# A change to a kernel

A Trainium2 kernel in raw Bass. Each change is traced through the code before it is run; then its result is given, and at the end why.

## The inputs

From the reference program:

~~~python
D_MODEL = 1024
BATCH = 1
SEQ = 256
DEPTH = 1
N_MEM = 256
HEAD_DIM = 64
FOX_HEADS = D_MODEL // HEAD_DIM
FOX_W = FOX_HEADS * HEAD_DIM
SB_HEADS = D_MODEL // HEAD_DIM
SB_W = SB_HEADS * HEAD_DIM
LRU_W = D_MODEL
LRU_BLOCKS = D_MODEL // HEAD_DIM
LRU_BW = LRU_W // LRU_BLOCKS
LRU_CONV = 4
LRU_C = 8.0
MEM_HEADS = 4
MEM_HD = D_MODEL // MEM_HEADS
MEM_W = MEM_HEADS * MEM_HD
N_BRANCH = 4
BRANCH_W = D_MODEL
D_FF = ((8 * D_MODEL // 3 + 255) // 256) * 256
FFN_CONV = 3
Q_BLOCK = 128
EPS = 1e-6
N_IN = 3 * FOX_W + FOX_HEADS + 2 * LRU_W + 3 * SB_W + MEM_W + N_BRANCH * D_MODEL
DEPTH_2 = 2
GRID_W = 64
CTX_LEN = 256
BRANCH_W_2 = 512
NA_HEADS = 8
NA_DH = BRANCH_W_2 // NA_HEADS
NA_WIN_R = 8
NA_WIN_C = 16
DA_HEADS = 4
DA_DH = 64
DA_VD = 2 * DA_DH
DA_QK = DA_HEADS * 2 * DA_DH
GM_GROUPS = 4
GM_CHUNK = 128
GM_GW = BRANCH_W_2 // GM_GROUPS
N_BRANCH_2 = 3
N_EXPERTS = 16
EC_CAPACITY = 2
EXPERT_FF = 1024
ROPE_THETA = 10000.0
ROPE_AXIS = DA_DH // 2
N_MOD = 6
def setup_inputs(seed=0):
    out = dict(first_inputs(seed))
    for name, value in second_inputs(seed + 1).items():
        if name != "x":
            out[name + "_2"] = value
    return out
def setup_inputs(seed=0):
    import zlib
    import numpy as np
    out = dict(_drawn_inputs(seed))
    spreads = {}
    factors = {'attn_norm_g': 5.416,
     'mem_norm_g': 8.0,
     'fox_q_norm_g': 8.0,
     'fox_k_norm_g': 8.0,
     'lru_conv_b': 4.619,
     'lru_b_a': 21.411,
     'lru_b_x': 8.0,
     'mem_q_norm_g': 8.0,
     'mem_k_norm_g': 8.0,
     'b_gate': 8.0,
     'ffn_norm_g': 4.198,
     'ffn_conv_b': 8.0,
     'g_norm1_2': 3.32,
     'g_norm2_2': 4.277,
     'na_rpb_2': 25.742,
     'da_lam_q1_2': 7.172,
     'da_lam_k1_2': 8.0,
     'da_lam_q2_2': 5.335,
     'da_lam_k2_2': 43.196,
     'da_subln_g_2': 25.078,
     'gm_ln_g_2': 5.86,
     'gm_ln_b_2': 8.0,
     'gm_b_s_2': 3.535}
    for name, (base, spread) in spreads.items():
        noise = np.random.default_rng([zlib.crc32(name.encode()), seed]).standard_normal(out[name].shape)
        drawn = base * np.exp(spread * noise) if base else spread * noise
        out[name] = jnp.asarray(drawn.astype(out[name].dtype))
    for name, factor in factors.items():
        out[name] = (out[name] * factor).astype(out[name].dtype)
    return out
~~~

## The kernel

This version passes the check below. Parts that the changes do not touch are left out, as marked.

~~~python
from contextlib import ExitStack, contextmanager
import numpy as np
import concourse.bass as bass
from concourse import mybir
F32 = mybir.dt.float32
F32R = mybir.dt.float32r
ACT = mybir.ActivationFunctionType
ALU = mybir.AluOpType
AX = mybir.AxisListType
P = 128
D = 1024
DC = D // P
T = 256
# ... lines 14 to 16 left out
FF = 2816
FC = FF // P
LAYERS = 2
BW = 512
BC = BW // P
NA_HEADS = BW // HD
EXPERTS = 16
CAP = 2 * T // EXPERTS
MODC = 6 * DC
GRID = 64
# ... lines 27 to 29 left out
R = 4
PIECE = 1024
WORDS = 2 * PIECE
AHEAD = 3
# ... lines 34 to 41 stand in the diff
                  ("sb_add", 2 * T), ("sb_neg", 2 * T), ("cos", T), ("sin", T), ("before", 2 * T),
                  ("slots", CAP), ("head_sum", DC * 16), ("row_sum", 4 * 16)):
    CONSTS[_name] = (_at, _at + _n)
# ... lines 45 to 55 left out
PAR2 = {}
# ... lines 57 to 59 left out
    PAR2[_name] = (_at, _at + _n)
    _at += _n
N_PAR2 = _at
N_PAR = max(N_PAR1, N_PAR2)
TILE = DC * 512
STREAM_WORDS = (6 + 4 + 6 + 6 + 16 + 2 + FC // 2) * TILE + FC * D \
# ... lines 66 to 71 stand in the diff
        self.p = 0
        self.s = 0
        self.g = 0
        self.i = None
        self.pieces_per = 0
# ... lines 77 to 79 left out
    def base(self, kind):
        return self.rounds.get(kind, 0)
    def add(self, kind, n):
        self.rounds[kind] = self.base(kind) + n
# ... lines 84 to 89 stand in the diff
        v = self.g // NB + k
        return v if self.i is None else v + self.i * self.banks_per
def one(i):
    return slice(i, i + 1) if isinstance(i, int) else bass.ds(i, 1)
def span(i, n):
    return slice(i * n, i * n + n) if isinstance(i, int) else bass.ds(i * n, n)
def build(nc, a, out):
    ctx = ExitStack()
    with ctx:
        sb = lambda name, shape: ctx.enter_context(nc.sbuf_tensor(name, shape, F32))
        sem = lambda name: ctx.enter_context(nc.semaphore(name))
        with ExitStack() as place:
            ring = place.enter_context(nc.sbuf_tensor("ring", [P, R, WORDS], F32))
# ... lines 103 to 106 left out
        A = ctx.enter_context(nc.sbuf_tensor("A", [P, 2, DC, 2 * T], F32R))
        AH, AL = A[:, 0], A[:, 1]
# ... lines 109 to 112 left out
        par = sb("par", [P, N_PAR])
        MOD = sb("MOD", [P, MODC, 2])
        gmod = sb("gmod", [P, DC, 2])
        small = sb("small", [P, 64])
        rowst = sb("rowst", [16, 2 * T])
        ps = ctx.enter_context(nc.psum_tensor("ps", [P, 8, 512], F32))
        def cst(name):
            lo, hi = CONSTS[name]
            return const[:, lo:hi]
        def p1(name, c=0, n=1):
            lo = PAR1[name][0] + c
            return par[:, lo:lo + n]
        def p2(name, c=0, n=1):
            lo = PAR2[name][0] + c
            return par[:, lo:lo + n]
        ident = cst("ident")
        ones = cst("ones")
        def wk(at, *shape):
            n = int(np.prod(shape))
            v = WK[:, at:at + n]
            if len(shape) == 1:
                return v
            names = "abcd"[:len(shape)]
            return v.rearrange(f"p ({' '.join(names)}) -> p {' '.join(names)}",
                               **{x: s for x, s in zip(names[1:], shape[1:])})
        def f32(x):
            return x.bitcast(F32)
        landed = [sem(f"landed{s}") for s in range(R)]
        hi_done = [sem(f"hi_done{j}") for j in range(4)]
        lo_done = [sem(f"lo_done{j}") for j in range(4)]
        piece_used = [sem(f"piece_used{j}") for j in range(4)]
        bank_full = [sem(f"bank_full{b}") for b in range(NB)]
        bank_free = [sem(f"bank_free{b}") for b in range(NB)]
# ... lines 146 to 152 left out
        pool_step = sem("pool_step")
# ... lines 154 to 168 left out
        sb_incl = sem("sb_incl")
        sb_logw = sem("sb_logw")
        sb_w = sem("sb_w")
        norm_sq = sem("norm_sq")
        norm_sd = sem("norm_sd")
        norm_r = sem("norm_r")
        x_hi = sem("x_hi")
# ... lines 176 to 188 stand in the diff
        lru_xc = sem("lru_xc")
        lru_ri = sem("lru_ri")
# ... lines 191 to 199 left out
        silu_c = sem("silu_c")
        split_c = sem("split_c")
# ... lines 202 to 206 left out
        aff_exp = sem("aff_exp")
        affinities = sem("affinities")
# ... lines 209 to 221 stand in the diff
            def __call__(self, ins):
                ins.then_inc(self.sem, 1)
                self.n += 1
                self.eng.wait_ge(self.sem, self.n if self.i is None else self.n + self.i * self.per)
        @contextmanager
        def loop(eng, cur, n, pieces=0, banks=0, steps=None, steps_per=0):
            assert pieces % (2 * R) == 0 and banks % NB == 0
            p0, g0, ahead = cur.p, cur.g, cur.s - cur.p
# ... lines 230 to 247 left out
        def split_hi(act, cur):
            j, slot, at = cur.s % 4, cur.s // 2 % R, cur.s % 2 * PIECE
            act.wait_ge(landed[slot], cur.piece_use(cur.s, 1, 16, 2 * R))
            if cur.s >= 4:
                act.wait_ge(piece_used[j], cur.piece_use(cur.s))
            nc.scalar.activation(piece_hi[:, j, :], ring[:, slot, at:at + PIECE], ACT.Copy).then_inc(hi_done[j], 1)
# ... lines 254 to 273 stand in the diff
            nc.tensor.matmul(out_, l[0], r[0], start=first, stop=False)
            nc.tensor.matmul(out_, l[0], r[1], start=False, stop=False)
            return nc.tensor.matmul(out_, l[1], r[0], start=False, stop=last)
        def bank_parts(pe, cur, parts, turn=False):
            b = cur.bank()
            if cur.g >= NB:
                pe.wait_ge(bank_free[b], cur.bank_use())
            for rows, at, n, pairs in parts:
                for k, (l, r) in enumerate(pairs):
                    if turn:
                        last = nc.tensor.transpose(ps[0:rows, b, at:at + n], l, r)
                    else:
                        last = nc.tensor.matmul(ps[0:rows, b, at:at + n], l, r,
                                                start=(k == 0), stop=(k == len(pairs) - 1))
            last.then_inc(bank_full[b], 1)
            cur.g += 1
        def read_bank(eng, cur, mine, op, piece=False):
            b = cur.bank()
            if mine:
                eng.wait_ge(bank_full[b], cur.bank_use(1))
                if piece:
                    eng.sem_inc(piece_used[cur.p % 4], 1)
                op(ps[:, b, :]).then_inc(bank_free[b], 1)
            cur.g += 1
            if piece:
                next_piece(eng, cur)
        def skip_fm(eng, cur, banks, kc=DC):
            for j in range(banks):
                read_bank(eng, cur, False, None, piece=(kc == DC or j % 2 == 1))
        def fm_banks(pe, cur, moving, n, banks, kc=DC, ready=None):
            for c in range(banks):
                b = cur.bank()
                if cur.g >= NB:
                    pe.wait_ge(bank_free[b], cur.bank_use())
                for k in range(kc):
                    block = c * kc + k
                    if block % 8 == 0:
                        hi, lo = piece_of(pe, cur)
# ... lines 312 to 314 left out
                    last = three(ps[:, b, 0:n], (hi[:, at], lo[:, at]), moving(k), k == 0, k == kc - 1)
# ... lines 316 to 338 left out
        def copies(eng, who, cur, dst, banks, n, scale=1.0, func=None, tm=False):
# ... lines 340 to 342 left out
                def op(bank, j=j):
                    if who == "act":
                        return nc.scalar.activation(dst(j), bank[:, 0:n], func or ACT.Copy, scale=scale)
                    return nc.vector.tensor_scalar(dst(j), bank[:, 0:n], scale, None, ALU.mult)
# ... lines 347 to 357 left out
        SQ = wk(0, DC, 2 * T)
# ... lines 359 to 361 left out
        def skip_banks(cur, n):
            cur.g += n
# ... lines 364 to 417 left out
            def product(r):
                pe.wait_ge(att_saved, CREDIT + base + r)
                for a, rows, col, pairs in at["pv"](r):
                    if a < len(chunks):
                        pe.wait_ge(att_copied, CREDIT + cbase + r * len(chunks) + a + 1)
                    for j, (l, m) in enumerate(pairs):
                        last = nc.tensor.matmul(ps[rows, 6 + col // 512, col % 512:col % 512 + T], l, m,
                                                start=(j == 0), stop=(j == len(pairs) - 1))
                last.then_inc(att_y, 1)
# ... lines 427 to 467 left out
            def save(r):
                act.wait_ge(att_y, CREDIT + base + r + 1)
                dst, src = at["save"](r)
                nc.scalar.activation(dst, src, ACT.Copy).then_inc(att_saved, 1)
# ... lines 472 to 534 left out
            def save(r):
                return y[:, r, y0:y0 + T], ps[:, 6, 0:T]
            return dict(n=n, nk=nk, diff=diff, bias=bias, qk=qk, pv=pv, save=save)
        YT = wk(6400 + 6144, 4, DC, T)
        QT, KT, VT = wk(6400, DC, T), wk(6400 + 2048, DC, T), wk(6400 + 4096, TT, D)
# ... lines 540 to 554 left out
                def op(bank, c=c):
                    dst = XT[:, c, col0:col0 + n]
                    if who == "act":
                        return nc.scalar.activation(dst, bank[:, 0:n], ACT.Copy)
                    return nc.vector.tensor_copy(dst, bank[:, 0:n])
                read_bank(eng, cur, (who == "act") == (c % 2 == 0), op)
        def main_norm_pe(pe, cur, n, split=True):
# ... lines 562 to 571 left out
        def main_norm_act(act, cur, steps, n, shift=None, split=True):
# ... lines 573 to 593 left out
        def main_norm_dve(dve, cur, steps, n, gain, shift=None, split=True):
# ... lines 595 to 631 left out
        def head_norm_pe(pe, cur, h, between=lambda: None):
# ... lines 633 to 647 left out
        def head_norm_act(act, cur, steps, h, after_squares=lambda: None, between=lambda: None):
# ... lines 649 to 657 left out
        def qk_written(eng, cur, behind=0):
            for g in (cur.g - behind - 2, cur.g - behind - 1):
                eng.wait_ge(bank_free[g % NB], g // NB + 1)
        def head_norm_dve(dve, cur, steps, h, between=lambda: None):
# ... lines 662 to 672 left out
                def op(bank, c=c):
                    for x, _, cols, gain, _ in h["parts"]:
                        ins = nc.vector.scalar_tensor_tensor(x[:, c, :], x[:, c, :], gain(c), bank[:, cols],
                                                             ALU.mult, ALU.mult)
                    return ins
# ... lines 678 to 685 left out
        def qk_pe(pe, cur, kq=0, kk=0, ready=None):
            fm_banks(pe, cur, in_a(kq)(T), T, DC, ready=ready)
            fm_banks(pe, cur, in_a(kk)(T), T, DC)
        def v_pe(pe, cur, kv=0):
            for _ in range(2):
                tm_tile(pe, cur, kv, TT)
        def qk_read(eng, who, cur, q_scale=1.0):
# ... lines 693 to 745 left out
        def sb_pe(pe, cur):
# ... lines 747 to 754 left out
            def sums(r):
                L = SB_L[r % 2]
# ... lines 757 to 836 left out
                def op(bank, c=c):
                    nc.scalar.activation(LR[:, c, :], bank[:, 0:T], ACT.Sigmoid, bias=p1("b_a", c))
                    return nc.scalar.activation(LI[:, c, :], bank[:, T:2 * T], ACT.Sigmoid, bias=p1("b_x", c))
# ... lines 840 to 883 left out
        def merge_loop(eng, cur, branches, kc, one_branch, steps=None, per=0):
# ... lines 885 to 911 left out
                        def op(bank, j=j):
                            b = {} if bias is None else {"bias": bias(i, 4 * h + j)}
                            return nc.scalar.activation(GATE[:, j, 0:n], bank[:, 0:n], ACT.Sigmoid, **b)
# ... lines 915 to 930 left out
                        def op(bank, j=j):
                            steps(nc.vector.tensor_tensor(GATE[:, j, 0:n], GATE[:, j, 0:n], bank[:, 0:n], ALU.mult))
                            m = MIXT[:, 4 * h + j, 0:n]
                            return nc.vector.tensor_tensor(m, m, GATE[:, j, 0:n], ALU.add)
# ... lines 935 to 948 left out
        def out_dve(dve, cur, n, gain=None):
# ... lines 950 to 953 left out
                    def op(bank, c=c):
                        if gain is None:
                            return nc.vector.tensor_tensor(XT[:, c, 0:n], XT[:, c, 0:n], bank[:, 0:n], ALU.add)
                        for st in range(n // T):
                            tok = slice(st * T, (st + 1) * T)
                            ins = nc.vector.scalar_tensor_tensor(XT[:, c, tok], bank[:, tok], gain(c, st),
                                                                 XT[:, c, tok], ALU.mult, ALU.add)
                        return ins
# ... lines 962 to 969 left out
        def up_loop(eng, cur, tile_, steps=None, per=0):
# ... lines 971 to 984 left out
        def up_dve(dve, cur, steps):
# ... lines 986 to 988 left out
            def tile_(n):
                for j in range(2):
                    f = FH[:, one(2 * n + j), :].squeeze(1)
                    def op(bank, j=j):
                        return nc.vector.tensor_copy(FG_RAW[:, j, :], bank[:, 0:T])
                    read_bank(dve, cur, True, op, piece=True)
                for j in range(2):
# ... lines 996 to 1003 left out
                    nc.vector.scalar_tensor_tensor(f[:, 2:T], FG_RAW[:, j, 0:T - 2], par1("ffn_w", 2 * n + j),
                                                   f[:, 2:T], ALU.mult, ALU.add).then_inc(conv_done, 1)
                    g = cur.g + j
                    dve.wait_ge(bank_full[g % NB], cur.bank_use(1 + g // NB - cur.g // NB))
                    dve.sem_inc(piece_used[cur.p % 4], 1)
# ... lines 1009 to 1011 left out
                    def op(bank, f=f):
                        return nc.vector.tensor_tensor(f, f, bank[:, 0:T], ALU.mult)
# ... lines 1014 to 1035 left out
            down_read(act, cur, None)
        def down_dve(dve, cur):
            split_x_dve(dve, cur, [(FH[:, s, :], FHR[:, 0, s, :], FHR[:, 1, s, :]) for s in FGROUPS])
# ... lines 1039 to 1117 stand in the diff
            steps(nc.vector.tensor_scalar(gmod[:, :, :], MOD[:, which * DC:(which + 1) * DC, :], 1.0, None, ALU.add))
            steps(nc.vector.tensor_tensor(gmod[:, :, :], gmod[:, :, :], gb, ALU.mult))
        def proj2_pe(pe, cur, nq, ready=None, between=lambda: None):
# ... lines 1121 to 1124 left out
        def proj2_read(eng, who, cur, nq, between=lambda: None):
# ... lines 1126 to 1145 left out
                    def op(bank, c=c):
                        return nc.vector.tensor_tensor(ROT[:, c, :], bank[:, 0:T], cst("sin"), ALU.mult)
# ... lines 1148 to 1196 left out
        def gmlp_mix_pe(pe, cur, tt, layer):
# ... lines 1198 to 1201 left out
            for m in range(tt):
                g = cur.g - tt
                pe.wait_ge(bank_free[g % NB], g // NB + 1)
                bank_parts(pe, cur, [(P, c * P, P, [(GU[:, m, c * P:(c + 1) * P], ident)]) for c in range(BC)], turn=True)
        def gmlp_mix_dve(dve, cur, steps, tt):
            for m in range(tt):
                def op(bank, m=m):
                    for g in range(4):
                        u = GU[:, m, g * P:(g + 1) * P]
                        ins = nc.vector.scalar_tensor_tensor(u, bank[:, g * P:(g + 1) * P], p2("b_s", g), u,
                                                             ALU.add, ALU.mult)
                    return ins
                read_bank(dve, cur, True, op)
            skip_banks(cur, tt)
        def gmlp_mix_act(act, cur, tt):
            skip_banks(cur, tt)
# ... lines 1218 to 1224 stand in the diff
        PH = wk(18432, 4, EXPERTS * CAP)
# ... lines 1226 to 1235 stand in the diff
            tt = 2 * st
            wr = p2("w_router", 0, DC * 16).rearrange("p (k e) -> p k e", k=DC)
            bank_parts(pe, cur, [(P, m * 16, 16, [(HF[:, k, m * P:(m + 1) * P], wr[:, k, :]) for k in range(DC)])
# ... lines 1239 to 1243 left out
            pe.wait_ge(affinities, cur.base("route") + 1)
            bank_parts(pe, cur, [(16, m * P, P, [(AFF[:, m, :], ident)]) for m in range(tt)], turn=True)
            g = cur.g - 1
            pe.wait_ge(bank_free[g % NB], g // NB + 1)
            for e in range(EXPERTS):
                bank_parts(pe, cur, [(P, 0, st * T, [(sel[:, e, :], AFFT[:, 0:st * T])])])
            pe.wait_ge(onehot, 2 * cur.base("route") + 1)
# ... lines 1251 to 1256 left out
            pe.wait_ge(onehot, 2 * cur.base("route") + 2)
# ... lines 1258 to 1262 left out
        def route_act(act, cur, steps, st):
            tt = 2 * st
            act.wait_ge(aff_logits, cur.base("route") + 1)
# ... lines 1266 to 1272 left out
            for m in range(tt):
                if m == 0:
                    act.wait_ge(bank_free[(cur.g - 1) % NB], (cur.g - 1) // NB + 1)
                nc.scalar.activation(H2_HI[:, m, :], H2[:, m, :], ACT.Copy).then_inc(h2_hi, 1)
# ... lines 1277 to 1283 stand in the diff
                        GT[:, s, 2 * half:2 * half + 2, :], bank.rearrange("p (g t) -> p g t", g=2), ACT.Copy))
            cur.add("route", 1)
        def route_pool(pool, cur, st):
            for m in range(2 * st):
# ... lines 1288 to 1293 stand in the diff
            aux = AUX[:, 0:tt]
            wide = lambda x: x.unsqueeze(2).to_broadcast([P, tt, 16])
            g = cur.g
            dve.wait_ge(bank_full[g % NB], g // NB + 1)
# ... lines 1298 to 1301 left out
            dve.wait_ge(aff_exp, cur.base("route") + 1)
            steps(nc.vector.tensor_reduce(aux, aff, AX.X, ALU.add))
            steps(nc.vector.reciprocal(aux, aux))
            nc.vector.tensor_tensor(aff, aff, wide(aux), ALU.mult).then_inc(affinities, 1)
            dve.wait_ge(affinities, cur.base("route") + 1)
            skip_banks(cur, 2 * tt + 1)
            before = cst("before").rearrange("p (m t) -> p m t", m=2)
            for e in range(EXPERTS):
                if e >= 2:
                    dve.wait_ge(bank_free[(cur.g - 2) % NB], (cur.g - 2) // NB + 1)
                def op(bank, e=e):
                    for s in range(st):
                        for m in range(2):
                            row, av = bank[:, s * T:(s + 1) * T], AFF[:, 2 * s + m, e:e + 1]
# ... lines 1316 to 1324 left out
            dve.wait_ge(bank_free[(cur.g - 1) % NB], (cur.g - 1) // NB + 1)
# ... lines 1326 to 1328 left out
            ph = PH.rearrange("p m (e s) -> p m e s", e=EXPERTS)
            for m in range(tt):
                ins = nc.vector.tensor_tensor(one_hot[:, m], slots, RANKS[:, 0, m, :].unsqueeze(2).to_broadcast([P, EXPERTS, CAP]),
                                              ALU.is_equal)
# ... lines 1333 to 1339 stand in the diff
            for m in range(tt):
                ins = nc.vector.tensor_tensor(ph[:, m], f32(one_hot[:, m]), AFF[:, m, :].unsqueeze(2).to_broadcast([P, EXPERTS, CAP]),
                                              ALU.mult)
# ... lines 1343 to 1481 stand in the diff
                                     for s in range(st)])
        def scatter_dve(dve, cur, st):
            for c in range(DC):
                def op(bank, c=c):
                    for s in range(st):
                        tok = slice(s * T, (s + 1) * T)
                        ins = nc.vector.scalar_tensor_tensor(XT[:, c, tok], bank[:, tok], MOD[:, 5 * DC + c, s:s + 1],
                                                             XT[:, c, tok], ALU.mult, ALU.add)
                    return ins
# ... lines 1491 to 1509 left out
        def _(sp):
            def load(t, j):
                sp.dma_start(ring[:, j, :], a["stream"][one(t)].rearrange("a p w -> (a p) w")).then_inc(landed[j], 16)
# ... lines 1513 to 1518 left out
            with sp.Fori(0, N_SLOTS // R - 1) as i:
                for j in range(R):
                    q = 2 * j + 1
                    sp.wait_ge(piece_used[q % 4], i * 2 + (q // 4 + 1))
# ... lines 1523 to 1796 left out
        def _(pool):
# ... lines 1798 to 1822 left out
            pool.dma_start(par[:, 0:N_PAR2], a["par2"][0]).then_inc(loads, 16)
# ... lines 1824 to 1826 left out
            for layer in range(LAYERS):
# ... lines 1828 to 1846 left out
                barrier(pool, cur)
                barrier(pool, cur)
# ... lines 1849 to 1855 stand in the diff
                if layer < LAYERS - 1:
                    pool.dma_start(par[:, 0:N_PAR2], a["par2"][layer + 1]).then_inc(loads, 16)
# ... lines 1858 to 1864 left out
def _rows(w):
    return w.reshape(-1, P, w.shape[1]).transpose(1, 0, 2)
def _stream(x):
    parts = []
    def put(w):
        parts.append(w.reshape(P, -1))
    def tm(w, lo, hi):
        w = _rows(w)
        for c in range(lo, hi, 512):
            put(w[:, :, c:c + 512])
# ... lines 1875 to 1892 left out
    fm(x["w_out"][0], 0, D)
    for j in range(FC // 2):
        fm(x["w_up"][0], j * 256, (j + 1) * 256)
# ... lines 1896 to 1902 stand in the diff
        for n in range(3):
            for h in range(2):
                lo = 8 * BW + n * D + h * 512
                fm(w, lo, lo + 512)
# ... lines 1907 to 1917 stand in the diff
    for w in parts:
        while w.shape[1]:
# ... lines 1920 to 1923 left out
def _constants():
# ... lines 1925 to 1930 left out
    row = (i[:, None] + P * np.arange(2)[None, :])
# ... lines 1932 to 1938 left out
    place = np.where((f < 32)[:, None], (t // GRID)[None, :], (t % GRID)[None, :]).astype(np.float32)
# ... lines 1940 to 1956 left out
    for name, (lo, hi) in CONSTS.items():
# ... lines 1958 to 1961 left out
def _params(table, values, n):
    par = np.zeros((P, n), np.float32)
    for name, (lo, hi) in table.items():
# ... lines 1965 to 2022 left out
~~~

## The check

Each version is built for the chip and then run in the instruction-level simulator with its race detector on. The run must end, and the outputs must be finite and agree with the reference within bounds. A version can fail by a data race, a semaphore race, a deadlock, NaN or inf, wrong values, a read of memory that it has not written, or a refusal by the build. The simulator fills memory that was never written with NaN and refuses most reads of bytes that still belong to an earlier tile. The race detector takes semaphore waits and drains, with what follows from them, as order. Queue order serves between TensorE's matmuls and transposes, except in the row-tile case below; on another engine it does not order a compute instruction's write after an earlier compute instruction's read, whatever the distance. It also counts as data races, when nothing orders them, two engines on one PSUM bank and 32-partition quadrant, reads included; two matmuls from different row tiles of one tiling mode into one bank and quadrant; and two Pool instructions in which different Q7 cores both read or both write the same 16 partitions, the cores being counted from each operand's start partition. A wait on an engine's compute instruction covers its earlier compute instructions. Most reads of SBUF or PSUM bytes last written under another tensor's name are refused, padding included.

## Change 1, to the kernel above

~~~diff
--- before.py
+++ after.py
@@ -34,8 +34,6 @@
 NB = 8
 CREDIT = 4
 WK_WORDS = 20736
-XS_CHUNK = 3 * 64
-XS_WORDS = DC * XS_CHUNK
 CONSTS = {}
 _at = 0
 for _name, _n in (("ident", P), ("tri", P), ("ones", P), ("swap", P), ("causal", 2 * T),
@@ -66,6 +64,17 @@
     + LAYERS * ((12 + 8) * TILE + 3 * 2 * (TILE + BC * 512) + (2 + 6 * EXPERTS) * TILE)
 N_SLOTS = STREAM_WORDS // WORDS + 2
 assert STREAM_WORDS % WORDS == 0
+ADA_PIECES = 12 * TILE // PIECE
+EXPERT_PIECES = 6 * TILE // PIECE
+PIECES = STREAM_WORDS // PIECE
+LAYER_PIECES = (PIECES - ((6 + 4 + 6 + 6 + 16 + 2 + FC // 2) * TILE + FC * D) // PIECE) // LAYERS
+RAW = np.zeros(PIECES + 64, bool)
+for _l in range(LAYERS):
+    _lo = PIECES - (LAYERS - _l) * LAYER_PIECES
+    RAW[_lo:_lo + ADA_PIECES] = True
+    RAW[_lo + LAYER_PIECES - EXPERTS * EXPERT_PIECES:_lo + LAYER_PIECES] = True
+RAW_BEFORE = np.concatenate([[0], np.cumsum(RAW)])
+assert ADA_PIECES % 8 == 0 and EXPERT_PIECES % 8 == 0
 class Cursor:
     def __init__(self, who):
         self.who = who
@@ -84,6 +93,9 @@
     def piece_use(self, piece, k=0, unit=1, period=4):
         v = unit * (piece // period + k)
         return v if self.i is None else v + self.i * (unit * (self.pieces_per // period))
+    def split_use(self, piece, k=0):
+        v = (piece - int(RAW_BEFORE[piece])) // 4 + k
+        return v if self.i is None else v + self.i * (self.pieces_per // 4)
     def bank(self):
         return self.g % NB
     def bank_use(self, k=0):
@@ -176,13 +188,12 @@
         x_lo = sem("x_lo")
         y_hi = sem("y_hi")
         y_lo = sem("y_lo")
-        moe_staged = sem("moe_staged")
         moe_h = sem("moe_h")
+        moe_g = sem("moe_g")
         moe_silu = sem("moe_silu")
         moe_hid = sem("moe_hid")
         moe_turned = sem("moe_turned")
         moe_copied = sem("moe_copied")
-        moe_split = sem("moe_split")
         moe_y = sem("moe_y")
         moe_saved = [sem(f"moe_saved{h}") for h in range(2)]
         lam_prod = sem("lam_prod")
@@ -209,13 +220,13 @@
         h2_hi = sem("h2_hi")
         h2_lo = sem("h2_lo")
         onehot = sem("onehot")
+        no_context = sem("no_context")
         conv_done = sem("conv_done")
         silu_done = sem("silu_done")
         gate_used = sem("gate_used")
         looped = [att_scores, att_nmax, att_read, att_exp, att_probs, att_turned, att_copied,
                   att_y, att_saved, sb_y, sb_saved, sb_z, sb_abs, sb_ln, sb_l,
-                  sb_incl, sb_logw, sb_w, moe_staged, moe_h, moe_silu, moe_hid, moe_turned, moe_copied,
-                  moe_split, moe_y, *moe_saved]
+                  sb_incl, sb_logw, sb_w]
         class Steps:
             def __init__(self, eng, sem):
                 self.eng, self.sem, self.n, self.i, self.per = eng, sem, 0, None, 0
@@ -254,20 +265,40 @@
             cur.s += 1
         def split_lo(dve, cur):
             j, slot, at = cur.s % 4, cur.s // 2 % R, cur.s % 2 * PIECE
-            dve.wait_ge(hi_done[j], cur.piece_use(cur.s, 1))
+            dve.wait_ge(hi_done[j], cur.split_use(cur.s, 1))
             nc.vector.tensor_tensor(ring_lo[:, slot, at:at + PIECE], ring[:, slot, at:at + PIECE],
                                     f32(piece_hi[:, j, :]), ALU.subtract).then_inc(lo_done[j], 1)
             cur.s += 1
         def next_piece(eng, cur, n=1):
             for _ in range(n):
                 cur.p += 1
+                if RAW[cur.s]:
+                    cur.s += 1
+                    continue
                 if cur.who == "act":
                     split_hi(eng, cur)
                 if cur.who == "dve":
                     split_lo(eng, cur)
+        def raw_piece(pe, cur):
+            slot, at = cur.p // 2 % R, cur.p % 2 * PIECE
+            assert RAW[cur.p]
+            pe.wait_ge(landed[slot], 16 * (cur.p // (2 * R) + 1))
+            cur.p += 1
+            return ring[:, slot, at:at + PIECE]
+        def raw_used(ins, cur):
+            ins.then_inc(piece_used[(cur.p - 1) % 4], 1)
+        def past_raw(eng, cur, n):
+            cur.p += n
+            while cur.s < cur.p + AHEAD:
+                if RAW[cur.s]:
+                    cur.s += 1
+                elif cur.who == "act":
+                    split_hi(eng, cur)
+                else:
+                    split_lo(eng, cur)
         def piece_of(pe, cur):
             j, slot, at = cur.p % 4, cur.p // 2 % R, cur.p % 2 * PIECE
-            pe.wait_ge(lo_done[j], cur.piece_use(cur.p, 1))
+            pe.wait_ge(lo_done[j], cur.split_use(cur.p, 1))
             cur.p += 1
             return piece_hi[:, j, :], ring_lo[:, slot, at:at + PIECE]
         def three(out_, l, r, first, last):
@@ -1039,79 +1070,68 @@
             def read(c):
                 return lambda bank: nc.vector.tensor_tensor(XT[:, c, 0:T], XT[:, c, 0:T], bank[:, 0:T], ALU.add)
             down_read(dve, cur, read)
-        cs = small[:, 40:56].rearrange("p (k s) -> p k s", k=DC)
-        AF = A.rearrange("p a k t -> p (a k t)")
-        ROWS = wk(0, 4, 512)
-        def split_place(at):
-            v = AF[:, at:at + XS_WORDS].rearrange("p (k c) -> p k c", k=DC)
-            return v[:, :, 0:64], v[:, :, 64:128]
-        def stationary(at, k):
-            at = at + k * XS_CHUNK
-            return AF[:, at:at + P], AF[:, at + 64:at + 64 + P]
-        CS_HI, CS_LO = split_place(0)
-        def rows_tile(pe, cur, xs, bank):
-            for j in range(4):
-                hi, lo = piece_of(pe, cur)
-                for q in range(2):
-                    k, w = 2 * j + q, slice(q * 512, q * 512 + 512)
-                    last = three(ps[:, bank, :], xs(k), (hi[:, w], lo[:, w]), k == 0, k == DC - 1)
-                if j < 3:
-                    last.then_inc(piece_used[(cur.p - 1) % 4], 1)
-            return last
+        ROWS = wk(0, 3, 512)
+        CS = wk(2048, DC, 32)
         def ada_pe(pe, cur):
             pe.wait_ge(split_c, cur.base("ada") + 1)
-            with loop(pe, cur, 3, pieces=16, banks=8):
-                rows_in = {}
-                def product(j):
-                    b = cur.bank()
-                    if cur.g >= NB:
-                        pe.wait_ge(bank_free[b], cur.bank_use())
-                    rows_tile(pe, cur, lambda k: stationary(0, k), b).then_inc(bank_full[b], 1)
-                    rows_in[j] = b, cur.bank_use(1)
-                    cur.g += 1
-                def turn(j):
-                    b, use = rows_in[j]
-                    pe.wait_ge(bank_free[b], use)
-                    bank_parts(pe, cur, [(P, 2 * c, 2, [(ROWS[0:2, j, c * P:(c + 1) * P], ident[0:2, 0:2])])
-                                         for c in range(4)])
-                product(0)
-                for j in range(1, 4):
-                    product(j)
-                    turn(j - 1)
-                turn(3)
+            filled = []
+            def product(g):
+                b = cur.bank()
+                if cur.g >= NB:
+                    pe.wait_ge(bank_free[b], cur.bank_use())
+                for k in range(DC):
+                    for q in range(4):
+                        if q % 2 == 0:
+                            piece = raw_piece(pe, cur)
+                        last = nc.tensor.matmul(ps[32 * q:32 * q + 32, b, :], CS[:, k, :],
+                                                piece[:, q % 2 * 512:q % 2 * 512 + 512], start=(k == 0), stop=(k == DC - 1))
+                        if q % 2 == 1 and (k, q) != (DC - 1, 3):
+                            raw_used(last, cur)
+                last.then_inc(bank_full[b], 1)
+                filled.append((b, cur.bank_use(1)))
+                cur.g += 1
+            def turn(g):
+                b, use = filled[g]
+                pe.wait_ge(bank_free[b], use)
+                bank_parts(pe, cur, [(P, c * P, P, [(ROWS[:, g, c * P:(c + 1) * P], ident)]) for c in range(4)], turn=True)
+            product(0)
+            product(1)
+            turn(0)
+            product(2)
+            turn(1)
+            turn(2)
             cur.add("ada", 1)
         def ada_act(act, cur, layer):
             act.wait_ge(loads, 16 * LOADS["par"][layer])
-            nc.scalar.activation(cs, p2("c", 0, 2 * DC).rearrange("p (k s) -> p k s", k=DC), ACT.Silu)\
-                .then_inc(silu_c, 1)
-            act.wait_ge(silu_c, 2 * cur.base("ada") + 1)
-            nc.scalar.activation(CS_HI[:, :, 0:2], cs, ACT.Copy).then_inc(silu_c, 1)
-            with loop(act, cur, 3, pieces=16, banks=8):
-                for _ in range(16):
-                    next_piece(act, cur)
-                skip_banks(cur, 8)
+            act.wait_ge(silu_c, cur.base("ada") + 1)
+            nc.scalar.activation(CS[:, :, 0:2], p2("c", 0, 2 * DC).rearrange("p (k s) -> p k s", k=DC), ACT.Silu)\
+                .then_inc(split_c, 1)
+            skip_banks(cur, 6)
+            past_raw(act, cur, ADA_PIECES)
             cur.add("ada", 1)
         def ada_dve(dve, cur, steps, layer):
+            nc.vector.memset(CS[:, :, :], 0.0).then_inc(silu_c, 1)
             dve.wait_ge(loads, 16 * LOADS["par"][layer])
-            dve.wait_ge(silu_c, 2 * cur.base("ada") + 2)
-            nc.vector.tensor_tensor(CS_LO[:, :, 0:2], cs, f32(CS_HI[:, :, 0:2]), ALU.subtract).then_inc(split_c, 1)
-            with loop(dve, cur, 3, pieces=16, banks=8) as i:
-                def rows(j):
-                    next_piece(dve, cur, 3)
-                    read_bank(dve, cur, True, lambda bank: nc.vector.tensor_copy(ROWS[0:2, j, :], bank[0:2, :]),
-                              piece=True)
-                def add_bias(j):
-                    def op(bank):
-                        lo = i * 16 + 4 * j
-                        b = par[:, bass.ds(lo + PAR2["b_ada"][0], 4)].unsqueeze(2).to_broadcast([P, 4, 2])
-                        return nc.vector.tensor_tensor(MOD[:, bass.ds(lo, 4), :],
-                                                       bank[:, 0:8].rearrange("p (c s) -> p c s", c=4), b, ALU.add)
-                    read_bank(dve, cur, True, op)
-                rows(0)
-                for j in range(1, 4):
-                    rows(j)
-                    add_bias(j - 1)
-                add_bias(3)
+            pieces = ADA_PIECES // 3
+            def rows(g):
+                cur.p += pieces - 1
+                read_bank(dve, cur, True, lambda bank: nc.vector.tensor_copy(ROWS[:, g, :], bank))
+                dve.sem_inc(piece_used[cur.p % 4], 1)
+                cur.p += 1
+            def add_bias(g):
+                def op(bank):
+                    lo = PAR2["b_ada"][0] + 16 * g
+                    b = par[:, lo:lo + 16].rearrange("p (q c) -> p c q", q=4).unsqueeze(3).to_broadcast([P, 4, 4, 2])
+                    mod = MOD[:, 16 * g:16 * g + 16, :].rearrange("p (q c) s -> p c q s", q=4)
+                    return nc.vector.tensor_tensor(mod, bank.rearrange("p (c q r) -> p c q r", c=4, q=4)[:, :, :, 0:2], b, ALU.add)
+                read_bank(dve, cur, True, op)
+            rows(0)
+            rows(1)
+            add_bias(0)
+            rows(2)
+            add_bias(1)
+            add_bias(2)
+            past_raw(dve, cur, 0)
             cur.add("ada", 1)
         def gmod_dve(dve, steps, g, which):
             gb = p2(g, 0, DC).unsqueeze(2).to_broadcast([P, DC, 2])
@@ -1218,7 +1238,7 @@
             for m in range(tt):
                 read_bank(act, cur, True, lambda bank, m=m: nc.scalar.activation(
                     Y2[:, 2, :, m * P:(m + 1) * P], bank.rearrange("p (c t) -> p c t", c=BC), ACT.Copy))
-        XIN = wk(0, DC, 2, EXPERTS * CAP)
+        XIN = wk(0, DC, EXPERTS, 2, CAP)
         YE = wk(8192, 2, 4, D)
         H2 = wk(8192, 4, D)
         GT = wk(16384, 2, 4, T)
@@ -1226,10 +1246,8 @@
         AFF = small[:, 0:64].rearrange("p (m e) -> p m e", m=4)
         H2_HI, H2_LO = (A[:, j].rearrange("p k t -> p (k t)").rearrange("p (m d) -> p m d", m=4) for j in range(2))
         ONE = WKR[:, 18432:18432 + 4 * EXPERTS * CAP].rearrange("p (m e) -> p m e", m=4)
-        XS_AT = [0, XS_WORDS]
-        HIDT_AT = 2 * XS_WORDS
-        HIDT_HI, HIDT_LO = split_place(HIDT_AT)
-        SG, HID = wk(18432, 2, 512), wk(18432 + 1024, 2, 512)
+        HID, SG = wk(18432, 2, 512), wk(18432 + 1024, 512)
+        HIDT = wk(18432 + 1536, 4, P)
         CMP, RANKS, AUX = wk(16384, 2, 8, T), wk(4096, 2, 4, EXPERTS), wk(4224, 8)
         AFFT = rowst
         def route_pe(pe, cur, st):
@@ -1277,7 +1295,8 @@
             skip_banks(cur, EXPERTS)
             for s in range(st):
                 for c in range(DC):
-                    read_bank(act, cur, c % 2 == 0, lambda bank, s=s, c=c: nc.scalar.activation(XIN[:, c, s, :], bank, ACT.Copy))
+                    read_bank(act, cur, c % 2 == 0, lambda bank, s=s, c=c: nc.scalar.activation(
+                        XIN[:, c, :, s, :], bank.rearrange("p (e i) -> p e i", e=EXPERTS), ACT.Copy))
             for s in range(st):
                 for half in range(2):
                     read_bank(act, cur, True, lambda bank, s=s, half=half: nc.scalar.activation(
@@ -1288,6 +1307,10 @@
                 pool.wait_ge(h2_hi, cur.base("h2") + m + 1)
                 nc.gpsimd.tensor_tensor(H2_LO[:, m, :], H2[:, m, :], f32(H2_HI[:, m, :]), ALU.subtract).then_inc(h2_lo, 1)
             cur.add("h2", 2 * st)
+            if st == 1:
+                pool.wait_ge(onehot, 2 * cur.base("route") + 1)
+                nc.gpsimd.memset(XIN[:, :, :, 1, :], 0.0).then_inc(no_context, 1)
+            cur.add("route", 1)
         def route_dve(dve, cur, steps, st):
             tt = 2 * st
             aff = AFF[:, 0:tt, :]
@@ -1333,7 +1356,8 @@
             ins.then_inc(onehot, 1)
             for s in range(st):
                 for c in range(DC):
-                    read_bank(dve, cur, c % 2 == 1, lambda bank, s=s, c=c: nc.vector.tensor_copy(XIN[:, c, s, :], bank))
+                    read_bank(dve, cur, c % 2 == 1, lambda bank, s=s, c=c: nc.vector.tensor_copy(
+                        XIN[:, c, :, s, :], bank.rearrange("p (e i) -> p e i", e=EXPERTS)))
             for b in range(NB):
                 last = cur.g - 1 - (cur.g - 1 - b) % NB
                 dve.wait_ge(bank_full[b], last // NB + 1)
@@ -1343,139 +1367,93 @@
             ins.then_inc(onehot, 1)
             skip_banks(cur, 2 * st)
             cur.add("route", 1)
-        HB = [0, 2]
-        def experts(eng, cur, one_expert, steps=None, per=0):
-            with loop(eng, cur, EXPERTS // 4, pieces=96, steps=steps, steps_per=per) as i:
-                for j in range(4):
-                    one_expert(i, j, cur.base("moe") + j + i * 4)
+        ROWS_E = 2 * CAP
+        def halves_pe(pe, cur, lhs, bank, k):
+            piece = raw_piece(pe, cur)
+            for n in range(2):
+                last = nc.tensor.matmul(ps[64 * n:64 * n + 64, bank, :], lhs, piece[:, n * 512:n * 512 + 512],
+                                        start=(k == 0), stop=(k == DC - 1))
+            if k < DC - 1:
+                raw_used(last, cur)
+            return last
+        def experts_pe(pe, cur, st):
+            e0 = cur.base("moe")
+            if st == 1:
+                pe.wait_ge(no_context, 1)
+            for e in range(EXPERTS):
+                n = e0 + e
+                h1, h3 = 2 * (e % 2), 2 * (e % 2) + 1
+                if n >= 2:
+                    pe.wait_ge(moe_hid, n - 1)
+                for k in range(DC):
+                    last = halves_pe(pe, cur, XIN[:, k, e].rearrange("p s i -> p (s i)"), h1, k)
+                last.then_inc(moe_h, 1)
+                for k in range(DC):
+                    last = halves_pe(pe, cur, XIN[:, k, e].rearrange("p s i -> p (s i)"), h3, k)
+                last.then_inc(moe_g, 1)
+                pe.wait_ge(moe_hid, n + 1)
+                if n >= 2:
+                    pe.wait_ge(moe_copied, n - 1)
+                for c in range(4):
+                    last = nc.tensor.transpose(ps[:, 4 + e % 2, c * P:(c + 1) * P], HID[:, e % 2, c * P:(c + 1) * P], ident)
+                last.then_inc(moe_turned, 1)
+                pe.wait_ge(moe_copied, n + 1)
+                if n >= 2:
+                    pe.wait_ge(moe_saved[0], n - 1)
+                    pe.wait_ge(moe_saved[1], n - 1)
+                for k in range(DC):
+                    at = k // 4 * 64
+                    last = halves_pe(pe, cur, HIDT[:, k % 4, at:at + 64], 6 + e % 2, k)
+                last.then_inc(moe_y, 1)
             cur.add("moe", EXPERTS)
-        def experts_pe(pe, cur, st):
-            rows = CAP * st
-            def turn(e, h):
-                pe.wait_ge(moe_hid, CREDIT + 2 * e + h + 1)
-                pe.wait_ge(moe_split, CREDIT + 2 * e + h - 1)
-                for c in range(4):
-                    last = nc.tensor.matmul(ps[:, 4 + h, c * rows:(c + 1) * rows],
-                                            HID[0:rows, h, c * P:(c + 1) * P], ident[0:rows, 0:rows],
-                                            start=True, stop=True)
-                last.then_inc(moe_turned, 1)
-            def down(n, j):
-                hi, lo = piece_of(pe, cur)
-                for q in range(2):
-                    k, w = 2 * j + q, slice(q * 512, q * 512 + 512)
-                    last = three(ps[:, 6 + n, :], stationary(HIDT_AT, k), (hi[:, w], lo[:, w]), k == 0, k == DC - 1)
-                if j < 3:
-                    last.then_inc(piece_used[(cur.p - 1) % 4], 1)
-                else:
-                    last.then_inc(moe_y, 1)
-            def one_expert(i, j, e):
-                xs = lambda k: stationary(XS_AT[j % 2], k)
-                pe.wait_ge(moe_staged, CREDIT + e + 1)
-                for h in range(2):
-                    pe.wait_ge(moe_hid, CREDIT + 2 * e + h - 1)
-                    rows_tile(pe, cur, xs, HB[h]).then_inc(piece_used[(cur.p - 1) % 4], 1)
-                    if h == 1:
-                        turn(e, 0)
-                    rows_tile(pe, cur, xs, HB[h] + 1).then_inc(moe_h, 1)
-                pe.wait_ge(moe_split, CREDIT + 2 * e + 1)
-                pe.wait_ge(moe_saved[0], CREDIT + e)
-                down(0, 0)
-                down(0, 1)
-                turn(e, 1)
-                pe.wait_ge(moe_saved[1], CREDIT + e)
-                down(1, 0)
-                down(1, 1)
-                pe.wait_ge(moe_split, CREDIT + 2 * e + 2)
-                down(0, 2)
-                down(0, 3)
-                down(1, 2)
-                down(1, 3)
-            experts(pe, cur, one_expert)
+        def save_expert(e, s, half, copy):
+            row = CAP * (e % 4)
+            return copy(YE[row:row + CAP, s, e // 4, half * 512:half * 512 + 512],
+                        ps[64 * half + CAP * s:64 * half + CAP * (s + 1), 6 + e % 2, :])
         def experts_act(act, cur, st):
-            rows = CAP * st
-            def silu(e, h):
-                act.wait_ge(moe_h, CREDIT + 2 * e + h + 1)
-                act.sem_inc(piece_used[(cur.p - 1) % 4], 1)
-                act.wait_ge(moe_hid, CREDIT + 2 * e + h - 1)
-                nc.scalar.activation(SG[0:rows, h, :], ps[0:rows, HB[h], :], ACT.Silu).then_inc(moe_silu, 1)
-            def copy_turned(e, h):
-                act.wait_ge(moe_turned, CREDIT + 2 * e + h + 1)
-                act.wait_ge(moe_y, CREDIT + 2 * e)
-                nc.scalar.activation(HIDT_HI[:, 4 * h:4 * h + 4, 0:rows],
-                                     ps[:, 4 + h, 0:4 * rows].rearrange("p (c s) -> p c s", c=4), ACT.Copy)\
-                    .then_inc(moe_copied, 1)
-            def one_expert(i, j, e):
-                next_piece(act, cur, 7)
-                cur.p += 1
-                silu(e, 0)
-                split_hi(act, cur)
-                next_piece(act, cur, 5)
-                copy_turned(e, 0)
-                next_piece(act, cur, 2)
-                cur.p += 1
-                silu(e, 1)
-                split_hi(act, cur)
-                next_piece(act, cur, 1)
-                copy_turned(e, 1)
-                next_piece(act, cur, 6)
-                cur.p += 1
-                act.wait_ge(moe_y, CREDIT + 2 * e + 2)
-                act.sem_inc(piece_used[(cur.p - 1) % 4], 1)
+            e0, p0 = cur.base("moe"), cur.p
+            def save(e):
+                act.wait_ge(moe_y, e0 + e + 1)
                 for s in range(st):
-                    ins = nc.scalar.activation(YE[CAP * j:CAP * (j + 1), s, one(i), 512:1024],
-                                               ps[CAP * s:CAP * (s + 1), 7:8, :], ACT.Copy)
+                    ins = save_expert(e, s, 1, lambda to, of: nc.scalar.activation(to, of, ACT.Copy))
                 ins.then_inc(moe_saved[1], 1)
-                split_hi(act, cur)
-            experts(act, cur, one_expert)
+            for e in range(EXPERTS):
+                n = e0 + e
+                act.wait_ge(moe_h, n + 1)
+                act.sem_inc(piece_used[(p0 + 24 * e + 7) % 4], 1)
+                if n >= 1:
+                    act.wait_ge(moe_hid, n)
+                nc.scalar.activation(SG, ps[:, 2 * (e % 2), :], ACT.Silu).then_inc(moe_silu, 1)
+                if e > 0:
+                    save(e - 1)
+                act.wait_ge(moe_turned, n + 1)
+                if n >= 1:
+                    act.wait_ge(moe_y, n)
+                nc.scalar.activation(HIDT, ps[:, 4 + e % 2, :].rearrange("p (c s) -> p c s", c=4), ACT.Copy).then_inc(moe_copied, 1)
+            save(EXPERTS - 1)
+            past_raw(act, cur, EXPERTS * EXPERT_PIECES)
+            cur.add("moe", EXPERTS)
         def experts_dve(dve, cur, st):
-            rows = CAP * st
-            def gate(e, h):
-                dve.wait_ge(moe_silu, CREDIT + 2 * e + h + 1)
-                dve.wait_ge(moe_turned, CREDIT + 2 * e + h - 1)
-                nc.vector.tensor_tensor(HID[0:rows, h, :], SG[0:rows, h, :], ps[0:rows, HB[h] + 1, :], ALU.mult)\
-                    .then_inc(moe_hid, 1)
-            def split_turned(e, h):
-                dve.wait_ge(moe_copied, CREDIT + 2 * e + h + 1)
-                k = slice(4 * h, 4 * h + 4)
-                nc.vector.tensor_tensor(HIDT_LO[:, k, 0:rows],
-                                        ps[:, 4 + h, 0:4 * rows].rearrange("p (c s) -> p c s", c=4),
-                                        f32(HIDT_HI[:, k, 0:rows]), ALU.subtract).then_inc(moe_split, 1)
-            def one_expert(i, j, e):
-                next_piece(dve, cur, 7)
-                gate(e, 0)
-                next_piece(dve, cur, 6)
-                split_turned(e, 0)
-                next_piece(dve, cur, 2)
-                gate(e, 1)
-                next_piece(dve, cur, 2)
-                split_turned(e, 1)
-                next_piece(dve, cur, 4)
-                cur.p += 1
-                dve.wait_ge(moe_y, CREDIT + 2 * e + 1)
-                dve.sem_inc(piece_used[(cur.p - 1) % 4], 1)
+            e0, p0 = cur.base("moe"), cur.p
+            def save(e):
+                dve.wait_ge(moe_y, e0 + e + 1)
+                dve.sem_inc(piece_used[(p0 + 24 * e + 23) % 4], 1)
                 for s in range(st):
-                    ins = nc.vector.tensor_copy(YE[CAP * j:CAP * (j + 1), s, one(i), 0:512],
-                                                ps[CAP * s:CAP * (s + 1), 6:7, :])
+                    ins = save_expert(e, s, 0, nc.vector.tensor_copy)
                 ins.then_inc(moe_saved[0], 1)
-                split_lo(dve, cur)
-                next_piece(dve, cur, 2)
-            experts(dve, cur, one_expert)
-        def experts_pool(pool, cur, steps, st):
-            def one_expert(i, j, e):
-                pool.wait_ge(moe_h, CREDIT + 2 * e - 2)
-                hi, lo = split_place(XS_AT[j % 2])
-                place = bass.ds(i * (4 * CAP) + j * CAP, CAP)
-                for s in range(st):
-                    ins = nc.gpsimd.tensor_copy(hi[:, :, CAP * s:CAP * (s + 1)], XIN[:, :, s, place])
-                steps(ins)
-                pool.sem_inc(pool_step, 1)
-                steps.n += 1
-                for s in range(st):
-                    to = slice(CAP * s, CAP * (s + 1))
-                    ins = nc.gpsimd.tensor_tensor(lo[:, :, to], XIN[:, :, s, place], f32(hi[:, :, to]), ALU.subtract)
-                ins.then_inc(moe_staged, 1)
-                cur.p += 24
-            experts(pool, cur, one_expert, steps=steps, per=8)
+            for e in range(EXPERTS):
+                n = e0 + e
+                if e > 0:
+                    save(e - 1)
+                dve.wait_ge(moe_g, n + 1)
+                dve.sem_inc(piece_used[(p0 + 24 * e + 15) % 4], 1)
+                dve.wait_ge(moe_silu, n + 1)
+                if n >= 2:
+                    dve.wait_ge(moe_turned, n - 1)
+                nc.vector.tensor_tensor(HID[:, e % 2, :], SG, ps[:, 2 * (e % 2) + 1, :], ALU.mult).then_inc(moe_hid, 1)
+            save(EXPERTS - 1)
+            past_raw(dve, cur, EXPERTS * EXPERT_PIECES)
+            cur.add("moe", EXPERTS)
         def scatter_pe(pe, cur, st):
             for c in range(DC):
                 bank_parts(pe, cur, [(P, s * T, T, [(YE[:, s, g, c * P:(c + 1) * P], GT[:, s, g, :]) for g in range(4)])
@@ -1849,7 +1827,7 @@
                 barrier(pool, cur)
                 route_pool(pool, cur, n // T)
                 barrier(pool, cur)
-                experts_pool(pool, cur, steps, n // T)
+                cur.p += EXPERTS * EXPERT_PIECES
                 barrier(pool, cur)
                 barrier(pool, cur)
                 n_loads += 4
@@ -1896,7 +1874,9 @@
         fm(x["w_up"][0], FF + j * 256, FF + (j + 1) * 256)
     fm(x["w_down"][0], 0, D)
     for l in range(LAYERS):
-        tm(x["w_ada_2"][l], 0, 6 * D)
+        w = _rows(x["w_ada_2"][l])
+        for c in range(0, 6 * D, 2048):
+            put(w[:, :, c:c + 2048])
         w = x["w_in_2"][l]
         for at, f in ((4, fm), (0, fm), (1, tm), (5, fm), (2, fm), (3, tm), (6, tm), (7, tm)):
             f(w, at * BW, (at + 1) * BW)
@@ -1907,11 +1887,8 @@
                 fm(x["w_branch_2"][l, n], h * 512, h * 512 + 512)
         fm(x["w_out_2"][l], 0, D)
         for e in range(EXPERTS):
-            for h in range(2):
-                tm(x["w_e1_2"][l, e], h * 512, h * 512 + 512)
-                tm(x["w_e3_2"][l, e], h * 512, h * 512 + 512)
-            for h in range(2):
-                tm(x["w_e2_2"][l, e][h * 512:(h + 1) * 512], 0, D)
+            for name in ("w_e1_2", "w_e3_2", "w_e2_2"):
+                put(_rows(x[name][l, e]))
     assert sum(w.shape[1] for w in parts) == STREAM_WORDS, (sum(w.shape[1] for w in parts), STREAM_WORDS)
     stream = np.zeros((N_SLOTS, P, WORDS), np.float32)
     at = 0
~~~

### Trace

1. The diff, hunk by hunk.
- Constants: `XS_*` go. `RAW` marks 48 ada pieces and 16·24 = 384 expert pieces per layer; `RAW_BEFORE` counts them.
- `split_use` is a new count for `hi_done` and `lo_done`.
- Semaphores: `moe_staged` and `moe_split` go, `moe_g` and `no_context` come, and the `moe_*` leave `looped`, losing `CREDIT`.
- `next_piece` skips raw pieces; `raw_piece`, `raw_used` and `past_raw` are new.
- Ada: `CS` at WK 2048..2304, `ROWS` 0..1536, six banks, four column tiles, `silu_c` and `split_c` reused.
- `XIN` becomes [DC, 16, 2, 32]. `HID`, `SG` and `HIDT` fill WK 18432..20480.
- `route_pool` gains a memset of `XIN[:, :, :, 1, :]`.
- Experts are unrolled: banks 0-3, 4-5 and 6-7, with new `piece_used` incrementers. `experts_pool` goes.
- The host stream is re-laid for `w_ada_2` and `w_e*_2`.

2. Does `split_use` match the `hi_done` count? Raw runs are multiples of 4 (48, 384), so each `j` loses equally. After the run, `(piece - RAW_BEFORE[piece]) // 4 + 1` equals the non-raw increments on `j`. `landed` and `piece_used` still count all pieces. Consistent.

3. How do SP and `split_hi` wait on `piece_used`? The SP loop has `q = 2 * j + 1` and `sp.wait_ge(piece_used[q % 4], i * 2 + (q // 4 + 1))`. It waits on the odd piece 8i+q of each slot, with value piece // 4 + 1, and then reloads the slot that holds that piece and the even one before it. `split_hi` waits `piece_used[j] >= s // 4`. Both are counts, so neither wait may be one that either of two unordered increments can meet.

4. Ada pieces. Layer 1's expert run ends at `PIECES`. The first part is (40+11)·4 + 22 = 226 pieces. A layer is 80 + 36 + 8 + 384 = 508 pieces. Ada starts at 226 and 734, both 2 mod 4; experts start at 350 and 858, both 2 mod 4. `product` takes 2 pieces per k, 16 per group. The PE marks 15; the last, 241 in group 0, has j = 1 and is marked by the DVE.

5. Where does that DVE mark sit? In `rows(0)`, `read_bank` waits `bank_full[b]`, issues the copy, and `dve.sem_inc(piece_used[cur.p % 4], 1)` follows, with `cur.p` = 241. That is after the PE's last matmul on 241, so the meaning is right. Piece 241's value is 241 // 4 + 1 = 61 on `piece_used[1]`.

6. Can the PE's mark for piece 245, also j = 1, overtake it? Piece 245 lies in slot 122 % 4 = 2. Its load waits on piece 237, a PE mark. `product(1)` waits `bank_free` for its bank's earlier use and `landed` only. Nothing ties it to the DVE's `sem_inc`. So 245's `raw_used` can bring `piece_used[1]` to 61, and SP's wait for piece 241 (i = 30, j = 0: 60 + 1 = 61) is met by either increment. The data stays safe, since PE matmuls complete in order (the Trainium skill, "TensorE: Matmul & The Clock Gate") and 245's end implies 241's. The wait itself has two unordered increments that can meet it.

7. Did the earlier code close this? There the PE reached piece p+4 only through `piece_of`, waiting `lo_done`, then `hi_done`, and `split_hi` held `act.wait_ge(piece_used[j], cur.piece_use(cur.s))`. That chain ordered the mark of p before any use of p+4, whichever engine made it. `raw_piece` waits on `landed[slot]` alone, with period 8, so the period-4 order is removed. The PE can advance up to piece 247 without the DVE's mark; piece 248 needs slot 0 reloaded, on exactly the ambiguous wait.

8. The entry to the raw run. `split_hi` runs `AHEAD` = 3 ahead, and piece 225's mark precedes 229's if the phase barrier orders them; those call sites are left out.

9. Experts, e = 0, p0 = 350. ACT marks 357 (j = 1) after `act.wait_ge(moe_h, n + 1)`. The PE goes straight into the h3 loop, with no wait on ACT, and marks 361 (j = 1). Slot of 361 is 180 % 4 = 0, loaded after 353. SP's wait for 357, value 90, can again be met by either. For 365, the DVE marks before `moe_hid`, and the PE waits `moe_hid >= n + 1` before 366 onward: ordered. For 373, the DVE marks in `save(0)` after `moe_y`, while the PE goes on to expert 1's piece 377 with no wait on `moe_saved`: unordered. The pattern repeats for e = 8 and e = 15.

10. `CS` and `ROWS`. The DVE memset increments `silu_c`; ACT waits `base + 1`, writes columns 0:2 and increments `split_c`; the PE waits for that. All 128 partitions of the bank are written by q = 0..3, so the full copy into `ROWS[:, g, :]` reads written bytes. `turn(g)` waits `bank_free[b]` at the copy's count. The four groups sit in separate quadrants, which the Trainium skill ("PSUM — Partial Sum Buffer") gives as independent for `first_mm`.

11. Ada values. A 2048-word row block per k is two pieces, chunk q = columns 2048g + 512q. After the transpose, element (c, q, r) is feature chunk 16g + 4q + c for stream r. `mod` and `b` use "(q c)". Matches.

12. Expert banks. h1/h3 reuse waits `moe_hid >= n - 1`, which follows `moe_silu`. `SG` is rewritten after `moe_hid >= n`. `HID[:, e % 2]` waits `moe_turned >= n - 1`; `HIDT` waits `moe_y >= n`; bank 6 + e % 2 waits both `moe_saved`. ACT reads partitions 64..127 and DVE 0..63 of that bank: different quadrants. `HIDT[:, k % 4, at:at + 64]` is hidden chunk 4·(k // 4) + k % 4 = k. These close.

13. The Pool memset. `XIN` covers WK 0..8192; `RANKS` at 4096..4224 and `AUX` at 4224 lie inside it, partly in s = 1 slices. The memset waits `onehot >= 2·base + 1`, raised by the last DVE read of `RANKS`, which covers earlier DVE work. The PE waits `no_context >= 1`. `SG` and `HID` overlay `PH`; the barrier before experts separates them, at call sites left out. `YE` writes land at partition 32·(e % 4), a quadrant start.

14. Operands. Raw matmuls take F32 from `ring` and `WK`, both operands alike. ACT's write of `XIN` through a 3-dim free pattern is plain striding. Whether `A`, `ring` aliasing (lines 103 to 106, left out) touches the name check cannot be seen.

15. Weighing. No build refusal, wrong index or unordered data access shows in the printed lines. The riskiest point is the set of `piece_used[1]` increments from two engines that nothing orders, first at piece 241 against 245 in layer 0's ada, then at 357 and 373 in every expert. The lack of order is structural on every schedule, though the memory accesses remain ordered through the PE. The forecast is a semaphore race on `piece_used[1]` at SP's reload wait.

Verdict before the run: it fails with a semaphore race (chance of passing: 27 in 100).

### Result

The version failed with a semaphore race.

~~~text
SemaphoreRace: PE (I-4737) increments semaphore 113:piece_used1 from 61 to 62 and is not ordered after SP (I-19656)'s wait for it >= 61, which can be met by DVE (I-17411) (incremented it to 61) and also by this update: on hardware the wait may pass after either.
~~~

## Trying a fix

Step 6 found this: SP's wait for at least 61 on `piece_used1` is piece 241's, DVE's increment to 61 is that mark, and PE's 61 to 62 is piece 245's. Step 9 gives the expert cases. `raw_piece` must order each mark after the mark four pieces earlier.

~~~diff
--- before.py
+++ after.py
@@ -283,4 +283,5 @@
             slot, at = cur.p // 2 % R, cur.p % 2 * PIECE
             assert RAW[cur.p]
+            pe.wait_ge(piece_used[cur.p % 4], cur.p // 4)
             pe.wait_ge(landed[slot], 16 * (cur.p // (2 * R) + 1))
             cur.p += 1
~~~

Piece 245 now waits for 61, so its mark follows every increment that SP's wait counted; 361 and 377 wait likewise for 90 and 94. No cycle shows: the DVE and ACT marks need only `bank_full`, `moe_h`, `moe_g` or `moe_y`, all raised earlier by the PE. Left-out call sites, the memory overlays and values of the experts remain untested, since the first race stopped the run, but the printed chains close. Chance of passing: 72 in 100.

The patched version passed the check.

The pass confirms that ordering each raw mark after the mark four pieces earlier ends the race; the patched version was not run on a chip. The patch cures the fault and also reaches ada's pair 257/261, the expert pairs and the entry to each raw run, none tested alone. Most added waits name the PE's own earlier marks, more order than needed, and some PE run-ahead is given up. "need only" is false: both engines also pass earlier waits in their queues, such as `loads` and, on ACT, `moe_hid`.

## Why change 1 failed

The message rests on this rule: an increment that a wait did not count must be ordered after that wait, or after the increments that it counted. Before the change, `piece_of` waited on `lo_done`, which followed `hi_done` and so the `piece_used[j]` wait in `split_hi`. That chain kept the mark of piece p+4 behind the mark of piece p, whichever engine made it.

Only the checker objects: the Trainium skill ("TensorE: Matmul & The Clock Gate") states that matmuls finish in program order, so 245's mark implies that 240 and 241 were read.

The trace in hindsight. Steps 5 to 7 decided it and hold. Step 9's expert pairs (357/361 and 373/377) never showed as failures; the patched version orders both, so no run tells whether they would have failed alone.

Step 15 names 357 and 373 as the places after 241 against 245, and no step names ada's second pair. The DVE marks piece 257 in `rows(1)`, and the PE marks piece 261 in `product(2)`. Between them the PE's `turn(0)` waits for the copy of group 0, and none of the PE's waits there covers the DVE's mark of 257, so these marks were unordered too. The patch orders them.

Two slips. Step 14 says "3-dim free pattern"; `XIN[:, c, :, s, :]` has two free dims, 16 by 32. Steps 9 and 15 carry the 373/377 pair to e = 15, but no expert follows that one in its layer; its next mark on the same semaphore belongs to a later phase.

Steps 8, 13 and 14 rested on left-out barriers and allocations, and step 3 on the left-out reload call. The patched version leaves the last three as they were and passes, which settles them for the simulator only. The pass does not settle step 8 for the failing version, because the new wait in `raw_piece` itself orders 229's mark after 225's; the failing run settles it, since its first report came only at 245's mark.

To carry over. When a change bypasses a pipeline stage (here the split, for raw pieces), list the waits that go with it. For each wait on a counting semaphore, check that every increment that it does not count is ordered after that wait, or after the increments that it counts.
